# A change to a kernel

A Trainium2 kernel in raw Bass. Each change is traced through the code before it is run; then its result is given, and at the end why.

## The inputs

From the reference program:

~~~python
D_MODEL = 1024
BATCH = 1
SEQ = 512
DEPTH = 1
CTX_LEN = 256
GRID_W = 64
N_MIXERS = 2
EPS = 1e-6
N_MOD = 6
HG_EXPAND = 128
HG_HEADS = D_MODEL // HG_EXPAND
HG_DV = D_MODEL // HG_HEADS
HG_CHUNK = 64
N_HG_PROJ = 5
POOL_WINDOWS = (2, 4, 8, 16)
POOL_GROUPS = len(POOL_WINDOWS)
POOL_GDIM = D_MODEL // POOL_GROUPS
N_EXPERTS = 16
N_EXPERT_GROUPS = 4
EXPERTS_PER_GROUP = N_EXPERTS // N_EXPERT_GROUPS
TOP_K = 2
D_EXPERT = 256
DEPTH_2 = 2
CHUNK = 64
N_CONV_LAYERS = (DEPTH_2 + 1) // 2
N_GDN_LAYERS = DEPTH_2 // 2
CONV_WIDTH = 3
GDN_HEADS = 8
GDN_HEAD_DIM = D_MODEL // GDN_HEADS
GDN_QK_DIM = GDN_HEADS * GDN_HEAD_DIM
GDN_V_DIM = GDN_HEADS * GDN_HEAD_DIM
GDN_CONV_WIDTH = 4
GDN_IN_DIM = 2 * GDN_QK_DIM + 2 * GDN_V_DIM + 2 * GDN_HEADS
N_GROUPS = 8
EXPERTS_PER_GROUP_2 = 8
N_EXPERTS_2 = N_GROUPS * EXPERTS_PER_GROUP_2
D_EXPERT_2 = D_MODEL // 4
D_SHARED = D_MODEL // 2
MOE_BLOCK = 128
NORM_EPS = 1e-6
_drawn_inputs = setup_inputs
def setup_inputs(seed=0):
    out = dict(first_inputs(seed))
    for name, value in second_inputs(seed + 1).items():
        if name != "x":
            out[name + "_2"] = value
    return out
def setup_inputs(seed=0):
    import zlib
    import numpy as np
    out = dict(_drawn_inputs(seed))
    spreads = {}
    factors = {'ctx': 27.267,
     'c_ctx': 6.793,
     'hg_lb_bwd': 2.975,
     'gdn_norm_w_2': 14.11,
     'moe_group_b_2': 5.052,
     'moe_expert_b_2': 5.57,
     'hg_lb_fwd': 4.157}
    for name, (base, spread) in spreads.items():
        noise = np.random.default_rng([zlib.crc32(name.encode()), seed]).standard_normal(out[name].shape)
        drawn = base * np.exp(spread * noise) if base else spread * noise
        out[name] = __import__('jax').numpy.asarray(drawn.astype(out[name].dtype))
    for name, factor in factors.items():
        out[name] = (out[name] * factor).astype(out[name].dtype)
    return out
~~~

## The kernel

This version passes the check below. Parts that the changes do not touch are left out, as marked.

~~~python
F = 1024
NTOK = 512
NCTX = 256
EPS = 1e-6
class Dry:
    def __getattr__(self, name):
        return lambda *a, **k: self
    def __enter__(self):
        return self
    def __exit__(self, *a):
        return False
    def __gt__(self, other):
        return self
class Line:
    def __init__(self, name, sem, marks):
        self.name, self.sem, self.marks = name, sem, marks
    def begin(self, e):
        self.e, self.n, self.passed = e, 0, {}
    def mark(self, *label):
        self.n += 1
        if label:
            self.marks[label] = (self.sem, self.n)
        return self.sem, 1
    def here(self):
        return (self.sem, self.n)
    def end(self, name):
        self.marks["end", name, self.name] = self.here()
    def wait_ge(self, *marks):
        for m in marks:
            if m is not None and m[1] > self.passed.get(m[0], 0):
                self.e.wait_ge(m[0], m[1])
                self.passed[m[0]] = m[1]
    def skip(self, before):
        if before:
            self.e.wait_ge(self.sem, before)
        if self.n > before:
            self.e.sem_inc(self.sem, self.n - before)
class Arrive:
    def __init__(self, sem, marks):
        self.sem, self.marks, self.n = sem, marks, 0
    def next(self, *label):
        self.n += 1
        if label:
            self.marks[label] = (self.sem, 16 * self.n)
        return self.sem, 16
    def skip(self, e, before):
        if before:
            e.wait_ge(self.sem, 16 * before)
        if self.n > before:
            e.sem_inc(self.sem, 16 * (self.n - before))
class Turn:
    def __init__(self, which, held):
        self.which, self.held, self.n = list(which), held, 0
    def take(self, done):
        i = self.which[self.n % len(self.which)]
        self.n += 1
        before, self.held[i] = self.held.get(i), done
        return i, before
def program(nc, I, out):
# ... lines 60 to 71 left out
    def sb(name, shape, dt=f32):
        return ctx.enter_context(nc.sbuf_tensor(name, shape, dt))
    def sem(name):
        return ctx.enter_context(nc.semaphore(name))
    RINGN = 8
    second = {}
    AR0 = RINGN * 2048
    for at_, n in ((2048, 2 * 2048), (6 * 2048 + 1024, 1024), (AR0 + 30976, 1024), (2 * 2048, 2 * 2048), (4 * 2048, 4 * 2048), (AR0 + 23040, 2048), (AR0 + 29184, 512), *((AR0 + o, 4096) for o in (6144, 8192, 12288, 16384, 18432, 20480, 27136)),
                   *((AR0 + o, 6144) for o in (0, 17408, 23552))):
        with nc.sbuf_tensor(f"before{at_}", [128, at_], f32):
            with nc.sbuf_tensor(f"second{at_}", [128, n], f32r) as second[at_]:
                pass
    ring = sb("ring", [128, RINGN * 2048])
    ar = sb("arena", [128, 32256])
    ident, ones, triS, b64 = (sb(n, [128, 128]) for n in ("ident", "ones", "triS", "b64"))
    trib, onesb = (sb(n, [128, 128], bf16) for n in ("trib", "onesb"))
    mf = sb("mf", [128, 128])
    mfi, mbi = sb("mfi", [128, 128], i32), sb("mbi", [128, 128], i32)
    mbc, mbsc, idc = (sb(n, [128, 64]) for n in ("mbc", "mbsc", "idc"))
    levc = [sb(f"lev{n}", [128, 64]) for n in (8, 16, 32, 64)]
    smask = sb("smask", [128, 768])
    iota = sb("iota", [128, 128])
    thr = sb("thr", [128, 24])
    epsc = sb("epsc", [128, 2])
    tok1 = sb("tok1", [128, 4])
    tile128 = sb("tile128", [128, 4])
    wrt = sb("wrt", [128, 584])
    cols = sb("cols", [128, 512])
    sc = sb("sc", [128, 24])
    mod1 = sb("mod1", [128, 96])
    mod2 = sb("mod2", [128, 96])
    nrm = sb("nrm", [128, 64])
# ... lines 104 to 110 stand in the diff
        for s in shape:
            n *= s
        v = ar[:, off:off + n]
        if len(shape) == 1:
            return v
        names = "abcd"[:len(shape)]
        return v.rearrange(f"p ({' '.join(names)}) -> p {' '.join(names)}", **dict(zip(names, shape)))
# ... lines 118 to 121 left out
    marks, bank_of, slot_of, pair_of = {}, {}, {}, {}
    state = {}
# ... lines 124 to 130 stand in the diff
    d_comb = [sem(f"d_comb{i}") for i in range(8)]
    d_over = [[sem(f"d_over{j}_{i}") for i in range(n)] for j, n in enumerate((8, 8, 8))]
    def at(*label):
        m = marks.get(label)
        if m is None and not state["dry"]:
            raise KeyError(label)
        return m
    def fresh(dry):
        state.clear()
        state["dry"] = dry
        state["slots"], state["banks"], state["pairs"] = {}, {}, {}
        state["ring"] = {i: Arrive(s, marks) for i, s in enumerate(d_ring + d_more)}
        state["d"] = {n: Arrive(s, marks) for n, s in d_sem.items()}
        state["comb"] = [Arrive(s, marks) for s in d_comb]
        state["over"] = [[Arrive(s, marks) for s in row] for row in d_over]
    def D(name):
        return state["d"][name]
    def banks(*which):
        return Turn(which, state["banks"])
    def slots(*which):
        return Turn(which, state["slots"])
# ... lines 152 to 155 left out
    def take(turn, *label, done=None):
        bank_of[label], before = turn.take(done or ("ev", *label))
        if before:
            P.wait_ge(at(*before))
# ... lines 160 to 166 left out
    def tr(o, i):
        return P.e.transpose(o, i, ident[:, :])
# ... lines 169 to 202 left out
        G.e.memset(o, v).then_inc(*G.mark(*label))
    def sel(o, i, pattern, base, cm, *label, op=ALU.is_ge, fillv=0.0):
# ... lines 205 to 211 stand in the diff
        a = ring[:, s * 2048:s * 2048 + n] if s < RINGN else spare[:, 0:n] if s == SPARE else view(EXTRA[s], n)
        return a.rearrange("p (k n) -> p k n", k=k)
    def load(turn, src, k, done, *label, n=2048):
        slot_of[label], before = turn.take(done)
        if before:
            S.wait_ge(at(*before))
        S.e.dma_start(unit(*label, k=k, n=n), src).then_inc(*state["ring"][slot_of[label]].next("ld", *label))
# ... lines 219 to 225 left out
    def high(done, *label):
        pair_of[label], before = state["pairs"]["turn"].take(done)
        A.wait_ge(at("ld", *label), at(*before) if before else None)
        act(pair(*label)[0], unit(*label), ACT.Copy, "hi", *label)
    def low(*label):
        hi, lo = pair(*label)
# ... lines 232 to 234 left out
        hi, lo = pair(*label)
# ... lines 236 to 243 left out
    xl = view(20480, 4, F)
    xc = view(24576, 2, F)
# ... lines 246 to 277 left out
    xn_d = nc.dram_tensor("xn_d", (NTOK, F), f32, kind="Internal").ap()
# ... lines 279 to 313 left out
        G.e.iota(ioti, pattern=[[1, 128]], base=0, channel_multiplier=0).then_inc(*G.mark())
# ... lines 315 to 324 left out
    MODS = [(I["w_mod"][0], 0, 2, colA[:, BM:BM + 48], m1)]
    MODS += [(I["ada_w_2"][i], 1, 1, colB[:, 48 * i:48 * i + 48], m2[i].unsqueeze(2)) for i in range(2)]
# ... lines 327 to 335 stand in the diff
        w, g, r = unit("mod", n, k=2), n // 4, n % 4
        late = g >= LATE
        rep_ = crep_late if late else crep[MODS[n // 24][1]]
        if late:
            b = take(state["late"], "modb", g, done=("ev", "mod", g)) if r == 0 else bank("modb", g)
        else:
            b = PS[:, 3, :]
            P.wait_ge(at("ev", "mod", g - 1) if r == 0 and g else None)
        P.wait_ge(at("ld", "mod", n), at("crep late") if late else at("crep"))
        for k in range(2):
            for j in range(4):
                i = mm(b[32 * j:32 * j + 32, 0:256], rep_[:, 2 * r + k, :], w[:, k, 256 * j:256 * j + 256], r == 0 and k == 0, r == 3 and k == 1)
        i.then_inc(*P.mark("ps", "mod", n))
    def mod_turn_pe(g, turn):
        b = take(turn, "modt", g)
        P.wait_ge(at("ev", "mod", g))
        for f in range(2):
            i = tr(b[:, f * 128:(f + 1) * 128], mod_rows(g)[:, f * 128:(f + 1) * 128])
        i.then_inc(*P.mark("ps", "modt", g))
    def mod_ac(n):
        g = n // 4
        if n % 4 == 3:
            late = g >= LATE
            A.wait_ge(at("ps", "mod", n), at("ps", "modt", g - 2) if 1 < g < LATE else None)
            act(mod_rows(g), bank("modb", g)[:, 0:256] if late else PS[:, 3, 0:256], ACT.Copy, "ev", "mod", g)
    def mod_ve(g):
        _, _, nv, bias, dest = MODS[g // 6]
        c = slice(8 * (g % 6), 8 * (g % 6) + 8)
        V.wait_ge(at("ps", "modt", g))
        tt(dest[:, c, :].rearrange("p (j f) v -> p f j v", f=2), bank("modt", g)[:, 0:256].rearrange("p (f j v) -> p f j v", j=4, v=32)[:, :, :, 0:nv],
           bc(bias[:, c].rearrange("p (j f) -> p f j", f=2).unsqueeze(3), 2, 4, nv), ALU.add, "ev", "modt", g)
    def ab(dst, g, mod, ch, *label):
        stt(dst[:, 0:8], mod[:, 8 * ch + 8:8 * ch + 16], 1.0, g, ALU.add, ALU.mult)
        cp(dst[:, 8:16], mod[:, 8 * ch:8 * ch + 8], *label)
    def first_sp():
        S.e.dma_start(xc, I["ctx"][0].rearrange("(t p) d -> p t d", p=128)).then_inc(*D("xc").next("ld", "xc"))
        S.e.dma_start(xl, I["x"][0].rearrange("(t p) d -> p t d", p=128)).then_inc(*D("xl").next("ld", "xl"))
        S.wait_ge(at("stage0"))
        for j, r, src in STAGED:
            S.e.dma_start(stage[r:r + src.shape[0], j, :], src).then_inc(*D("stage").next("ld", "stage"))
        turn = slots(*range(8))
        for n in range(8):
            mod_sp(n, turn)
        S.wait_ge(at("ld", "mod", 6))
        load2(slots(1), cols_of(w_in, F), "v", 0)
        S.wait_ge(at("ld", "mod", 7))
        turn = slots(2, 3, 17, 18)
# ... lines 383 to 385 left out
        for o, src in ROWS:
            S.e.dma_start(o, src.partition_broadcast(128)).then_inc(*D("rows").next("ld", "rows"))
    def first_pe():
        turn = state["all"] = banks(0, 1, 2, 4, 5, 6, 7)
# ... lines 390 to 461 left out
        turn = slots(1, 0)
# ... lines 463 to 465 left out
        turn = state["all"]
# ... lines 467 to 545 left out
    def value_gp():
# ... lines 547 to 549 left out
        for ne, c_, p in ((16, 64, 128),):
            o = y_ds[ne][ne * c_:, :]
            G.e.dma_start(o.rearrange("(t p) d -> p t d", p=p), bc(zrow[0:p].unsqueeze(1), o.shape[0] // p, F)).then_inc(*D("zero").next("zero"))
# ... lines 553 to 570 left out
    hs = small[:, 96:128].rearrange("p (t h) -> p t h", h=8)
    hraw = {key: ring[:, o:o + 1024].rearrange("p (k n) -> p k n", k=8)
            for key, o in ((0, 2048), ("q", 3072), (1, 6 * 2048))}
# ... lines 574 to 583 stand in the diff
        S.e.dma_start(hraw[key], w_in[:, c0:c0 + 128].rearrange("(k p) n -> p k n", p=128)).then_inc(*D(f"z{key}" if key != "q" else "zq").next("ld", "h", key, h))
    def ahead_sp(it):
        h, d = it // 2, it % 2
# ... lines 587 to 589 left out
    def hgrn_sp():
# ... lines 591 to 593 left out
        turn = slots(0, SPARE, 4)
        state["slots"][4] = ("ps", "v", 3, 2)
        for n in range(12, 15):
            mod_sp(n, turn)
        ahead_sp(0)
        ahead_sp(1)
        for it in range(16):
            if it == 14:
# ... lines 602 to 608 stand in the diff
        h, d = it // 2, it % 2
        b = take(state["zl"], "zl", it)
        hi, lo = h2p[7]
# ... lines 612 to 627 left out
        hi, lo = h2p[5]
# ... lines 629 to 634 left out
    def scores_pe(it):
        d, i_ = it % 2, it % 2
        turn = state["body"]
        ba, bb = take(turn, "kda", it), take(turn, "kdb", it)
        P.wait_ge(at("ve", it))
        for t in range(6):
            i = tr((ba if t < 4 else bb)[:, (t % 4) * 128:(t % 4) * 128 + 128], kd[i_][:, t * 128:(t + 1) * 128])
# ... lines 642 to 651 left out
    def states_pe(it):
        h, d = it // 2, it % 2
        for s0 in (0, 4):
            b = take(state["body"], "kv", it, s0)
            P.wait_ge(at("ev", "kda", it), at("ev", "kdb", it))
            for x_, t in enumerate(state_order(d)[s0:s0 + 4]):
                i = mm(b[:, x_ * 128:(x_ + 1) * 128], kdT[:, t, :], v[:, t, 128 * h:128 * h + 128], True, True)
            i.then_inc(*P.mark("ps", "kv", it, s0))
    def outputs_pe(it):
        h, d, i_ = it // 2, it % 2, it % 2
        b = take(state["body"], "o", it)
# ... lines 663 to 667 left out
        i.then_inc(*P.mark("ps", "o", it))
    def state_order(d):
# ... lines 670 to 676 stand in the diff
            pass
        for half in range(2):
# ... lines 679 to 682 left out
        for it in range(16):
            Z = proj_pe(it + 2) if it < 14 else iter(())
# ... lines 685 to 696 stand in the diff
            next(Z, None)
            mods_pe(ms[1:2])
            states_pe(it)
            next(Z, None)
            mods_pe(ms[2:3])
# ... lines 702 to 705 left out
            mods_pe(ms[3:4])
        P.end("hgrn")
    def split_ac(key, it, slot):
# ... lines 709 to 712 left out
        elif key == "q":
# ... lines 714 to 764 left out
    def hgrn_ac():
# ... lines 766 to 770 left out
        for it in range(16):
# ... lines 772 to 781 left out
                squares_ac(it - 1)
            if it % 2 and it < 13:
# ... lines 784 to 793 stand in the diff
    def split_ve(key, it, slot):
        h = it // 2
        label = ("hq", h) if key == "q" else ("h", it)
        V.wait_ge(at("ld", "h", key, h), at("hi", *label))
        hi, lo = h2p[slot]
# ... lines 799 to 843 left out
    def scores_ve(it):
        d = it % 2
        V.wait_ge(at("ps", "sc", it), V.here())
        V.e.copy_predicated(scT[d], bc((mfi, mbi)[d][:, :].unsqueeze(1), 4, 128), bank("sc", it).rearrange("p (t c) -> p t c", c=128)).then_inc(*V.mark("ev", "sc", it))
    def states_ve(it):
# ... lines 849 to 852 left out
        before = None
        for s0 in (0, 4):
# ... lines 855 to 857 left out
            for x_, t in enumerate(some):
# ... lines 859 to 864 left out
                else:
                    stt(dst, before, dec[i][:, t:t + 1], kv, ALU.mult, ALU.add, *label)
                before = dst
# ... lines 868 to 872 left out
    def hgrn_ve():
# ... lines 874 to 880 left out
        for it in range(16):
            E = elem_ve(it + 1) if it < 15 else iter(())
            next(E, None)
# ... lines 884 to 898 stand in the diff
                split_ve((it + 3) % 2, it + 3, 7)
            if it == 14:
# ... lines 901 to 910 left out
        for it in range(16):
            elem_gp(it)
    def transposed2_pe(src, name, turn, stage):
        bs = [take(turn, name, k) for k in range(8)]
        for t in range(4):
            P.wait_ge(at("xn", stage, t))
            for k in range(8):
                i = tr(bs[k][:, t * 128:(t + 1) * 128], src[:, t, k * 128:(k + 1) * 128])
# ... lines 919 to 939 left out
    def row_gp(col, diag, name, *before):
        G.wait_ge(*before)
# ... lines 942 to 953 left out
        hi, lo = pair(name, u)
# ... lines 955 to 991 left out
    def gate_sp():
        turn = slots(0, 1)
# ... lines 994 to 996 left out
        S.wait_ge(at("ps", "g", 3, 1))
        S.e.dma_start(x, I["x"][0].rearrange("(t p) d -> p t d", p=128)).then_inc(*D("x").next("ld", "x"))
        turn = slots(2, 3, 0)
# ... lines 1000 to 1011 left out
        turn = state["all"]
# ... lines 1013 to 1094 left out
    def gate_gp():
        G.end("hgrn")
        meet(G, "hgrn")
        row_gp(m1[:, 16:24, 0], view(10240, F), "g1row", at("gts"))
        G.wait_ge(G.here())
        mixed_gp({0: ABS1[:, 32:48], 1: abn[0][1]}, "ab_d", "abp")
    def mixed_gp(mods, out_, in_):
        for i, a in mods.items():
            G.e.dma_start(ab_d[i].rearrange("s (k p) -> p s k", p=128), a.rearrange("p (s k) -> p s k", k=8),
                          allow_slow_non_contiguous=True).then_inc(*D("ab_d").next(out_))
        G.wait_ge(at(out_))
        for i in mods:
            G.e.dma_start(abm[i].rearrange("p (s k) -> p s k", k=8), ab_d[i].rearrange("s (p k) -> p s k", p=128),
# ... lines 1108 to 1114 stand in the diff
    AT = [view(22528 + 256 * i, 2, 128) for i in range(2)]
    YB = [view(23040 + 1024 * i, F) for i in range(2)]
    YP = [second[AR0 + 23040][:, 1024 * i:1024 * i + 1024] for i in range(2)]
    WT = second[AR0 + 29184][:, :]
    GROW, DIAG = view(25088, F), view(26112, F)
# ... lines 1120 to 1122 left out
    FROW = view(27136, F)
    YG = [view(16384 + 1024 * t, F) for t in range(4)]
    def square(src, c, *label):
        act(DIAG, src, ACT.Square, accum_out=rs[:, c:c + 1])
        rsqrt(rs[:, c:c + 1], F, *label)
    def norm_x(name, t):
        A.wait_ge(at("sq2", name, t))
        act(XN[:, t, :], x[:, t, :], ACT.Copy, "xn", name, t, scale=rs[:, 4 + t:5 + t])
    def norm_mixed_ve(name, t):
        V.wait_ge(at("sq2", name, t))
        ts(XN[:, t, :].rearrange("q (k p) -> q k p", k=8), x[:, t, :].rearrange("q (p k) -> q k p", k=8), rs[:, 4 + t:5 + t], None, ALU.mult, None, "xn", name, t)
    def norm_x_ve(name, t):
        V.wait_ge(at("sq2", name, t))
# ... lines 1136 to 1142 left out
    def tiles_ac(name, first, after):
        for i in range(6):
            if i < 4:
                first(i)
            if 1 <= i <= 4:
                after(i - 1)
            if i >= 2:
                norm_x(name, i - 2)
    def again_ac(name, t):
        A.wait_ge(at("x", name, t))
        square(x[:, t, :], 4 + t, "sq2", name, t)
# ... lines 1154 to 1263 left out
    MO = [Moe(0, "h", 16, abm[0], (I["moe_w_gate"][0], I["moe_w_up"][0], I["moe_w_down"][0]), None, m1[:, 40:48, 0], [I["router_w"]])]
# ... lines 1265 to 1280 left out
    def overflow(m, line, count, body, *arrivals):
        def rest(j):
            body(m.NS + j)
            if j + 1 < m.NV:
                maybe(line, count > m.G_ * (j + 1), lambda: rest(j + 1), *arrivals)
        j0 = m.NP - m.NS
        maybe(line, count > m.G_ * j0, lambda: rest(j0), *arrivals)
    def router_sp(m):
        if m.i:
            S.wait_ge(at("ps", "L", m.i - 1))
        c = 0
        for src in m.router:
            n = src.shape[1]
            S.e.dma_start(m.wr[:, :, c:c + n], src.rearrange("(p k) n -> p k n", p=128), allow_slow_non_contiguous=True).then_inc(*D(f"router{m.i}").next("router", m.i))
            c += n
    def moe_load(m, turn, n, ws, hs_=None):
# ... lines 1297 to 1302 left out
    def extra_load(m, turn, n, ws):
        S.wait_ge(at("ei", m.i))
        for w in ws:
            for h in range(m.G_):
                src, j = None, m.G_ * (n - m.NS) + h
                if not state["dry"]:
                    e = S.e.value_load(m.eii[0:1, j:j + 1], min_val=0, max_val=m.NE - 1)
# ... lines 1310 to 1313 left out
    def moe_load_more(m, turn, n, count):
        apart = {(0, 0): 8, (0, 1): 11, (1, 0): 13} if m.shared and n == m.NS else {}
        if apart:
            state["slots"][13] = ("ps", "sd", m.i, 3, 1)
        for w in range(3):
            for h in range(m.G_):
                j = m.G_ * (n - m.NS) + h
                wt, k = m.weights[w], (8, 8, 2)[w]
                mine = slots(apart[w, h]) if (w, h) in apart else turn
                arrive = state["ring"][mine.which[mine.n % len(mine.which)]]
                def fetch():
                    src = None
                    if not state["dry"]:
                        e = S.e.value_load(m.eii[0:1, j:j + 1], min_val=0, max_val=m.NE - 1)
                        src = wt[bass.ds(e, 1)].rearrange("a (p k) n -> p (a k) n", p=128)
                    load(mine, src, k, done_with(m, n, w), "m", m.i, n, w, h)
                if h:
                    maybe(S, count > j, fetch, arrive)
                else:
                    fetch()
# ... lines 1334 to 1341 left out
        load(slots((11, 8)[j]), m.shared[2][256 * j:256 * j + 256, :].rearrange("(k p) n -> p k n", p=128), 2, ("ps", "sd", m.i, 3, 1), "sd", m.i, j)
    def expert_sp(m, turn, n, w, h):
# ... lines 1344 to 1350 stand in the diff
            expert_sp(m, turn, 0, w, h)
        for q in range(2):
# ... lines 1353 to 1355 left out
        S.wait_ge(at("xn_d", m.i), at("ps", "h2T", m.i, 3, 1))
# ... lines 1357 to 1362 left out
            expert_sp(m, turn, 1, 1, h)
    def moe_sp(m, turn):
# ... lines 1365 to 1370 stand in the diff
            S.wait_ge(at("xn_d", m.i), at("ps", "h2T", m.i, 3, 1))
            moe_load(m, slots(9, 10), 0, (2,))
            moe_load(m, slots(17, 18), 2, (0,))
            moe_load(m, slots(8), 2, (1,), (0,))
            moe_load(m, turn, 2, (1,), (1,))
        for n in range(m.NP):
            if m.shared and 2 <= n <= 5:
                piece_sp(m, n + 2)
            if m.shared and n in (6, 8):
                if n == 6:
                    state["slots"][11] = ("tokf2", m.i)
                else:
                    state["slots"][8] = ("ps", "sh", m.i, 1, 1, 1)
                shared_down_sp(m, n // 8)
            if n > 1 or n and m.shared:
                moe_load(m, turn, n - 1, (2,))
            if (0 if m.shared else 1) < n < m.NP - 1:
                moe_load(m, turn, n + 1, (0, 1))
        count = count_of(m, S)
# ... lines 1390 to 1403 stand in the diff
    def turn_pe(m, n):
        turn = state["units"]
# ... lines 1406 to 1412 stand in the diff
        b2 = take(turn, "gu", m.i, n, 0), take(turn, "gu", m.i, n, 1)
        P.wait_ge(at("ev", "ta", m.i, n), at("ev", "tb", m.i, n))
        for w, b in enumerate(b2):
            P.wait_ge(*(at("ld", "m", m.i, n, w, h) for h in range(m.G_)))
            us = [unit("m", m.i, n, w, h) for h in range(m.G_)]
            for k in range(8):
                for h in range(m.G_):
                    i = mm(b[m.hs2[h], 0:256], XGT[n % 2][:, k, m.C * h:m.C * h + m.W], us[h][:, k, :], k == 0, k == 7)
# ... lines 1421 to 1423 left out
    def hidden_pe(m, n):
        b = take(state["units"], "hid", m.i, n)
        P.wait_ge(at("ev", "gu", m.i, n, 1))
        for f in range(2):
            i = tr(b[:, f * 128:(f + 1) * 128], AA[n % 2][:, f * 128:(f + 1) * 128])
        i.then_inc(*P.mark("ps", "hid", m.i, n))
    def down_pe(m, n):
        turn = state["units"]
        b2 = take(turn, "down", m.i, n, 0), take(turn, "down", m.i, n, 1)
        P.wait_ge(at("ev", "hid", m.i, n), *(at("ld", "m", m.i, n, 2, h) for h in range(m.G_)))
        us = [unit("m", m.i, n, 2, h, k=2) for h in range(m.G_)]
        for f, b in enumerate(b2):
            for k in range(2):
                for h in range(m.G_):
# ... lines 1438 to 1448 left out
        turn = state["side"]
# ... lines 1450 to 1471 left out
    def prep_pe(m):
        b = take(state["all"], "crow", m.i)
        P.wait_ge(at("bb", m.i), at("router", m.i))
# ... lines 1475 to 1477 left out
    def prep_ve(m, step):
        if step == 0:
            V.wait_ge(at("ld", "abp late" if m.i == 2 else "abp"))
# ... lines 1481 to 1523 left out
    def moe_pe(m):
        some, state["units"], state["side"] = banks(*range(7)), *((banks(*range(5), 7), banks(5, 6)) if m.shared else (banks(*range(6)), banks(6, 7)))
        take(banks(7), "L", m.i)
        for t in range(4):
            b2 = take(some, "h2T", m.i, t, 0), take(some, "h2T", m.i, t, 1)
            P.wait_ge(at("xn", m.before, t))
# ... lines 1530 to 1536 left out
        more = shared_pe(m) if m.shared else iter(())
# ... lines 1538 to 1573 left out
        count = count_of(m, P)
# ... lines 1575 to 1637 left out
    def steps(n):
        for _ in range(n):
            yield
# ... lines 1641 to 1654 left out
    def unit_of(m):
# ... lines 1656 to 1658 left out
        V.e.tensor_single_scalar(hi, hi, m.G_ - 1, ALU.bitwise_and).then_inc(*V.mark())
# ... lines 1660 to 1767 left out
    def more_places_ve(m, step):
# ... lines 1769 to 1782 left out
        elif step == 1:
            pp, ee, oo, bb, ff = m.pp, m.ee, m.oo, m.bb, m.ff
# ... lines 1785 to 1816 left out
    def moe_ve(m):
# ... lines 1818 to 1820 left out
        more = shared_ve(m) if m.shared else iter(())
# ... lines 1822 to 1850 left out
        count = count_of(m, V)
# ... lines 1852 to 1896 left out
    def down_ac(m, n):
        if m.shared:
            for f in range(2):
                A.wait_ge(at("ps", "down" if f else "down0", m.i, n), at("ps", "cm", m.i, n - 1, 3, 1) if n else at("ev", "share", m.i), at("ev", "share2", m.i) if n >= m.NS else None)
# ... lines 1901 to 1903 left out
        A.e.dma_start(m.y_d[128 * n:128 * n + 128, :], YB[n % 2]).then_inc(*D(f"y{n % 2}").next("y", m.i, n))
# ... lines 1905 to 1912 left out
    def h2T_ac(m, t):
        A.wait_ge(at("xn", m.before, t))
        A.e.dma_start(xn_d[128 * t:128 * t + 128, :], XN[:, t, :]).then_inc(*D(f"xn_d{m.i}").next("xn_d", m.i))
        A.wait_ge(at("ps", "h2T", m.i, t, 1))
        act(H2T[:, 4:8, t * 128:(t + 1) * 128], bank("h2T", m.i, t, 1).rearrange("p (k s) -> p k s", s=128), ACT.Copy, "ev", "h2T", m.i, t, 1)
    def moe_ac(m):
        A.wait_ge(at("ld", "abp late" if m.i == 2 else "abp"))
# ... lines 1920 to 1930 left out
        more = shared_ac(m) if m.shared else iter(())
# ... lines 1932 to 1934 left out
        for n in range(m.NP):
            gate_up_ac(m, n)
            for _ in range(4 * (n == 0) + side_steps(n)):
                next(more, None)
            if n == m.NP - 1:
                for _ in more:
                    pass
                tables()
            if m.shared is None and n + 1 < m.NP:
# ... lines 1944 to 1946 left out
            if m.shared and n + 1 < m.NP:
# ... lines 1948 to 1952 left out
        count = count_of(m, A)
        down_ac(m, m.NP - 1)
# ... lines 1955 to 1959 left out
        overflow(m, A, count, one, D("y0"), D("y1"))
# ... lines 1961 to 1968 left out
        for t in range(4):
            if t < 3:
# ... lines 1971 to 1983 stand in the diff
        G.wait_ge(at(*m.after))
        fill(m.M[:, 4:5], 0.0, "mz", m.i)
        for o in XG:
            fill(o, 0.0, "zx", m.i)
        if m.i == 0:
            G.wait_ge(at("sq2", m.before, 3))
            row_gp(m.gate_col, DIAG, ("row", m.i))
        for n in range(m.NP):
            gather_gp(m, n)
            if n == 5 and m.shared:
                G.wait_ge(at("sq2", m.before, 3), at("ps", "gu", m.i, 1, 1))
# ... lines 1995 to 1997 left out
        count = count_of(m, G)
        overflow(m, G, count, lambda n: gather_gp(m, n))
        if m.shared:
            fill(RTY[:, 0:1], 0.0, "passed", m.i)
            if m.i == 1:
                G.wait_ge(at("ps", "cm", m.i, m.NB - 1, 0, 0))
                fill(crep_late, 0.0)
                gcp(crep_late[:, :, 0], sc[:, 16:24], "crep late")
# ... lines 2006 to 2010 left out
        for i in range(8):
            G.e.indirect_dma_start(
                out=m.ybuf[i], out_offset=None, in_=m.y_d, in_offset=bass.IndirectOffsetOnAxis(ap=m.yi[:, i // 2, i % 2:i % 2 + 1], axis=0),
# ... lines 2014 to 2017 left out
    y2 = part(8192), part(12288)
# ... lines 2019 to 2031 left out
        turn = slots(0, 1, 2, 3)
# ... lines 2033 to 2038 left out
        turn = state["all"]
# ... lines 2040 to 2057 left out
    def conv_ve():
        low("cv", 0)
        transposed2_ve(hc2, "c0", abn[0][0], H2T)
        for n in weights_of(CVS, lambda w: low(*w)):
# ... lines 2062 to 2064 left out
            for f in range(2):
# ... lines 2066 to 2073 left out
                elif s == 0:
                    V.wait_ge(at("ps", "cv", n, f))
                    tt(y, y, b, ALU.mult, "ev", "cv", n, f)
                    V.wait_ge(at("hi", "y2", ft))
# ... lines 2078 to 2088 left out
    def conv_ac():
        A.wait_ge(at("ps", "down", 0, MO[0].NB - 1))
# ... lines 2091 to 2135 left out
    tl, rtl = Place(ar, 30720, 32256), Place(ring, 3 * 2048, 8 * 2048)
    GR, RR = tl(512), tl(512)
    osq = view(30720, 8, 128)
    baT, ba = tl(128), tl(4, 16)
# ... lines 2140 to 2158 left out
    graw = [ring[:, 1024 * i:1024 * i + 1024].rearrange("p (k n) -> p k n", k=8) for i in range(2)]
    gparts = [[second[2048][:, 2048 * i + 1024 * m:2048 * i + 1024 * m + 1024].rearrange("p (k n) -> p k n", k=8) for m in range(2)] for i in range(2)]
    def tile_of(j):
        s, h = GW[j]
# ... lines 2163 to 2169 stand in the diff
        P.end("gdn")
        meet(P, "gdn")
        state["all"] = banks(3, 4, 5, 6, 7)
        U = units_pe()
        next(U)
        b = take(state["all"], "ba")
# ... lines 2176 to 2180 left out
        i.then_inc(*P.mark("ps", "ba"))
        return U
    def gates_pe():
        turn = state["all"]
        yield
        b = take(turn, "bat")
        P.wait_ge(at("ev", "ba"))
        tr(b[:, 0:128], baT).then_inc(*P.mark("ps", "bat"))
        for g in range(LATE, 18):
            mod_turn_pe(g, turn)
# ... lines 2191 to 2194 left out
        for x_, (m, src) in enumerate(((mf, gg), (b64, gg), (ident, beta))):
            o = b[:, 32 * x_:32 * x_ + 32].rearrange("p (t c i) -> p t c i", c=2, i=4)
            for c in range(2):
# ... lines 2198 to 2204 stand in the diff
        V.wait_ge(at("ps", "cm", 1, MO[1].NB - 1, 3, 1), at("passed", 1), V.here())
        V.e.memset(WBA[:, :, 16:32], 0.0).then_inc(*V.mark("wba0"))
# ... lines 2207 to 2210 left out
    def gates_ve():
        V.wait_ge(at("ps", "ba"))
        cp(baT, bank("ba")[:, 0:128], "ev", "ba")
        yield
        V.wait_ge(at("ps", "bat"))
        cp(ba, bank("bat")[:, 0:128].rearrange("p (t n) -> p t n", n=32)[:, :, 0:16], "ev", "bat")
        tt(gg, ba[:, :, 8:16], bc(ROWV["dt"].unsqueeze(1), 4, 8), ALU.add, "gg0")
# ... lines 2218 to 2227 left out
        for g in range(LATE, 18):
            mod_ve(g)
        mods_used_ve(1, 1, "gts late")
# ... lines 2231 to 2233 left out
        places = lambda x_: b[:, 32 * x_:32 * x_ + 32].rearrange("p (n i) -> p n i", i=4)
        cp(gcP, places(0))
        tt(gkP, places(1), gcP, ALU.subtract)
        cp(beP, places(2), "ev", "gc")
# ... lines 2238 to 2244 stand in the diff
        yield
    def gates_first_ac():
        A.wait_ge(at("x", "m1", 3))
        A.e.dma_start(x_d.rearrange("(t p) d -> p t d", p=128), x).then_inc(*D("x_d").next("x_d"))
# ... lines 2249 to 2252 left out
    def gates_ac():
        yield
        A.wait_ge(at("ev", "bat"))
        act(beta, ba[:, :, 0:8], ACT.Exp, "be", scale=-1.0)
# ... lines 2257 to 2267 left out
    def gates_gp():
        G.end("gdn")
        meet(G, "gdn")
        G.wait_ge(at("gts late"))
        mixed_gp({2: abn[1][1]}, "ab_d late", "abp late")
# ... lines 2273 to 2302 left out
    def heads_sp():
        for j, (s, h) in enumerate(GW):
            S.wait_ge(at("lo", "gw", j - 2) if j > 1 else at(*state["slots"][0]))
            c0 = F * s + 128 * h
            S.e.dma_start(graw[j % 2], wi[:, c0:c0 + 128].rearrange("(k p) n -> p k n", p=128)).then_inc(*D(f"z{j % 2}").next("ld", "gw", j))
# ... lines 2308 to 2354 left out
        turn, T = state["sol"], Ts[i % 2]
# ... lines 2356 to 2424 left out
        hi, lo = gparts[j % 2]
# ... lines 2426 to 2514 left out
    def high_unit(j):
        A.wait_ge(at("ld", "gw", j), at("ps", "pre", j - 2) if j > 1 else at(*state["before gdn"][j]))
# ... lines 2517 to 2624 left out
        hi, lo = pair("go", u)
# ... lines 2626 to 2661 left out
        turn = state["all"] = banks(4, 5, 6, 7, 0, 1, 2, 3)
# ... lines 2663 to 2735 left out
    def chunks_ac():
# ... lines 2737 to 2759 left out
        add_rows_ac("go", "g", MO[2])
# ... lines 2761 to 2767 left out
    def gdn_sp():
        S.e.dma_start(WBA[:, :, 0:16], wi[:, 4096:4112].rearrange("(k p) n -> p k n", p=128), allow_slow_non_contiguous=True).then_inc(*D("wba").next("ld", "wba"))
        state["before gdn"] = [state["slots"][s_] for s_ in (1, 2)]
# ... lines 2771 to 2774 left out
        S.wait_ge(*(at("end", "heads", o) for o in ("pe", "ve", "ac", "gp")))
        state["slots"][3] = None
        turn = slots(3, 0)
        for u in range(1, 4):
            load2(turn, cols_of(w_out, 256 * u), "go", u)
        S.wait_ge(at("lo", "oT2", 1, 3))
        S.e.dma_start(x, x_d.rearrange("(t p) d -> p t d", p=128)).then_inc(*D("x2").next("ld", "x2"))
        state["slots"].update({s_: ("ps", "rc", 7, 1) for s_ in (1, 2)})
        state["slots"].update({s_: ("ps", "go", 3, 1) for s_ in (4, 5, 6, 7)})
    def sync(e):
        S.begin(e)
        first_sp()
        router_sp(MO[0])
        value_sp()
# ... lines 2789 to 2799 stand in the diff
        value_pe()
        hgrn_pe()
        gate_pe()
        moe_pe(MO[0])
        conv_pe()
        moe_pe(MO[1])
        heads_pe()
        chunks_pe()
        moe_pe(MO[2])
    def vector(e):
# ... lines 2810 to 2815 left out
        moe_ve(MO[0])
        conv_ve()
        moe_ve(MO[1])
        heads_ve()
        chunks_ve()
        moe_ve(MO[2])
    def scalar(e):
# ... lines 2823 to 2828 left out
        moe_ac(MO[0])
        conv_ac()
        moe_ac(MO[1])
        heads_ac()
        chunks_ac()
        moe_ac(MO[2])
        e.wait_ge(d_sem["out"], 16 * D("out").n)
    def gpsimd(e):
# ... lines 2837 to 2841 left out
        moe_gp(MO[0])
        conv_gp()
        moe_gp(MO[1])
        heads_gp()
        chunks_gp()
        moe_gp(MO[2])
    fresh(True)
    for engine in (sync, tensor, vector, scalar, gpsimd):
# ... lines 2850 to 2864 left out
def kernel(**inputs):
    import numpy as np
# ... lines 2867 to 2873 stand in the diff
        arrays[f"in_{name}"] = a
        aps[name] = nc.dram_tensor(f"in_{name}", a.shape, mybir.dt.from_np(a.dtype), kind="ExternalInput").ap()
    out = nc.dram_tensor("out_0", (1, NTOK, F), mybir.dt.float32, kind="ExternalOutput").ap()
# ... lines 2877 to 2879 left out
~~~

## The check

Each version is built for the chip and then run in the instruction-level simulator with its race detector on. The run must end, and the outputs must be finite and agree with the reference within bounds. A version can fail by a data race, a semaphore race, a deadlock, NaN or inf, wrong values, a read of memory that it has not written, or a refusal by the build. The simulator fills memory that was never written with NaN and refuses most reads of bytes that still belong to an earlier tile.

## Change 1, to the kernel above

~~~diff
--- before.py
+++ after.py
@@ -104,7 +104,7 @@
     small = sb("small", [128, 256])
     lbc = sb("lbc", [128, 80])
     vec = sb("vec", [128, 432])
-    spare = sb("spare", [128, 2048])
+    spare = sb("spare", [128, 3072])
     PS = ctx.enter_context(nc.psum_tensor("PS", [128, 8, 512], f32))
     def view(off, *shape):
         n = 1
@@ -124,7 +124,7 @@
     P, V, A, G = (Line(n, sem(n + "_done"), marks) for n in ("pe", "ve", "ac", "gp"))
     S = Line("sp", None, marks)
     d_ring = [sem(f"d_ring{i}") for i in range(8)]
-    d_more = [sem(f"d_more{i}") for i in range(12)]
+    d_more = [sem(f"d_more{i}") for i in range(13)]
     names_of_loads = ("xc", "xl", "stage", "rows", "z0", "z1", "zq", "x", "wba", "x2", "router0", "router1", "router2",
                       "xn_d0", "xn_d1", "xn_d2", "y0", "y1", "xg0", "xg1", "xg2", "x_d", "out", "zero", "ab_d", "abp")
     d_sem = {n: sem("d_" + n) for n in names_of_loads}
@@ -205,7 +205,7 @@
         G.wait_ge(G.here())
         G.e.affine_select(out=o, in_=i, pattern=pattern, compare_op=op, fill=fillv,
                           base=base, channel_multiplier=cm).then_inc(*G.mark(*label))
-    EXTRA = {8: 14336, 9: 4096, 10: 6144, 11: 29768, 12: 23040, 13: 27136, 14: 25088, 15: 14336, 16: 15360, 17: 8192, 18: 10240}
+    EXTRA = {8: 14336, 9: 4096, 10: 6144, 11: 29768, 12: 23040, 13: 27136, 14: 25088, 15: 14336, 16: 15360, 17: 8192, 18: 10240, 20: 17408}
     SPARE = 19
     def unit(*label, k=8, n=2048):
         s = slot_of.get(label, 0)
@@ -327,9 +327,9 @@
     def mod_sp(n, turn):
         c, r = 1024 * (n % 24 // 4), 256 * (n % 4)
         load(turn, MODS[n // 24][0][r:r + 256, c:c + 1024].rearrange("(k p) n -> p k n", p=128), 2, ("ps", "mod", n), "mod", n)
-    LATE = 15
+    LATE = 16
     crep_late = view(28928, 8, 32)
-    mrows_late = [view(29952 + 256 * i, 256) for i in range(3)]
+    mrows_late = [view(29952 + 256 * i, 256) for i in range(2)]
     def mod_rows(g):
         return mrows_late[g - LATE] if g >= LATE else mrows[g % 2]
     def mod_pe(n):
@@ -574,10 +574,11 @@
     h2p = {s_: [second[4 * 2048][:, (s_ - 4) * 2048 + 1024 * i:(s_ - 4) * 2048 + 1024 * i + 1024].rearrange("p (k n) -> p k n", k=8)
                 for i in range(2)] for s_ in (5, 7)}
     MODS_OF = [[] for _ in range(16)]
-    MODS_OF[0] = [15]
-    for it, n in enumerate((4, 2, 2, 4, 4, 4, 2, 2, 4, 4, 4, 2, 2, 4)):
-        MODS_OF[it + 1] = [MODS_OF[it][-1] + 1 + j for j in range(n)]
-    ENDS = [ms[-1] // 4 if ms and ms[-1] % 4 == 3 else None for ms in MODS_OF]
+    n = 15
+    for it, places in enumerate(("23", "0123", "0123", "01", "23", "0123", "0123", "0123", "01", "23", "0123", "0123", "0123", "0123", "012")):
+        MODS_OF[it] = [n + places.index(q) if q in places else None for q in "0123"]
+        n += len(places)
+    ENDS = [next((n // 4 for n in ms if n and n % 4 == 3), None) for ms in MODS_OF]
     def half_sp(key, h, done):
         c0 = {"q": 0, 0: 2 * F, 1: 3 * F}[key] + 128 * h
         S.wait_ge(at(*done))
@@ -602,7 +603,8 @@
                 state["slots"].update({s_: ("ps", "z", 15) for s_ in (1, 2, 3)})
                 load2(slots(1), cols_of(w_in, 4 * F), "g", 0)
             for n in MODS_OF[it]:
-                mod_sp(n, turn)
+                if n:
+                    mod_sp(n, turn)
             if it < 12:
                 ahead_sp(it + 2)
     def proj_pe(it):
@@ -670,7 +672,10 @@
         return [0, 1, 2, 3, 4] if d == 0 else [1, 0, 5, 4, 3]
     def mods_pe(ns):
         for n in ns:
-            mod_pe(n)
+            if n:
+                mod_pe(n)
+            if n and n > 12 and n % 4 == 0:
+                mod_turn_pe(n // 4 - 1, state["body"])
     def hgrn_pe():
         state["q"], state["zl"], state["z"], state["body"] = banks(0), banks(1), banks(2), banks(*range(4, 8))
         for _ in proj_pe(0):
@@ -685,12 +690,10 @@
             ms = MODS_OF[it]
             scores_pe(it)
             if it == 15:
-                mod_turn_pe(14, state["body"])
-                state["banks"][3] = ("ev", "mod", 14)
+                mod_turn_pe(15, state["body"])
+                state["banks"][3] = ("ev", "mod", 15)
                 state["all"] = banks(*ALL)
                 gated_half_pe(hg2, "g", 0, 0, state["all"], latent)
-            elif it and ENDS[it - 1]:
-                mod_turn_pe(ENDS[it - 1], state["body"])
             mods_pe(ms[0:1])
             if it % 2 and it < 14:
                 q_pe((it + 1) // 2, 1)
@@ -784,10 +787,10 @@
                 split_ac("q", it + 3, 5)
             next(E, None)
             if it == 14:
-                state["pairs"]["turn"] = Turn((1, 0), {0: ("ps", "mod", 59), 1: ("ps", "z", 15)})
+                state["pairs"]["turn"] = Turn((1, 0), {0: ("ps", "mod", 63), 1: ("ps", "z", 15)})
                 high(("ps", "g", 0, 1), "g", 0)
-            for n in MODS_OF[it]:
-                mod_ac(n)
+            if ENDS[it]:
+                mod_ac(4 * ENDS[it] + 3)
             if it < 13:
                 split_ac((it + 3) % 2, it + 3, 7)
         squares_ac(15)
@@ -884,15 +887,15 @@
             if it:
                 output_ve(it - 1)
             turned_ve(it)
-            scores_ve(it)
             if 1 <= it < 15 and ENDS[it - 1]:
                 mod_ve(ENDS[it - 1])
+            scores_ve(it)
             if it % 2 == 0 and 2 <= it <= 12:
                 split_ve("q", it + 2, 5)
             next(E, None)
             states_ve(it)
             if it == 15:
-                mod_ve(14)
+                mod_ve(15)
                 low("g", 1)
             next(E, None)
             if it < 13:
@@ -1108,7 +1111,7 @@
                           allow_slow_non_contiguous=True).then_inc(*D("abp").next("ld", in_))
     XN, H2T = view(4096, 4, F), view(8192, 8, 512)
     RT0 = 12288
-    XG = [view(16384 + 1024 * i, F) for i in range(3)]
+    XG = [view(16384, F), spare[:, 2048:3072]]
     XGT = [view(19456 + 1024 * i, 8, 128) for i in range(2)]
     SG = [view(21504 + 256 * i, 256) for i in range(2)]
     AA = [view(22016 + 256 * i, 256) for i in range(2)]
@@ -1344,7 +1347,7 @@
         load(turn, m.weights[w][m.G_ * n + h].rearrange("(p k) n -> p k n", p=128), 8, done_with(m, n, w), "m", m.i, n, w, h)
     def begin_sp(m, turn):
         free = ("ps", "cv", 11, 1) if m.i == 1 else ("ps", "rc", 7, 1)
-        state["slots"].update({12: free, 13: free, 14: ("sq2", m.before, 3), 15: m.after, 16: m.after, 9: None, 10: None})
+        state["slots"].update({12: free, 13: free, 20: ("lo", "y2", 7) if m.i == 1 else m.after, 14: ("sq2", m.before, 3), 15: m.after, 16: m.after, 9: None, 10: None})
         expert_sp(m, slots(12), 0, 0, 0)
         expert_sp(m, slots(13), 0, 0, 1)
         for w, h in ((0, 2), (0, 3), (1, 0), (1, 1)):
@@ -1365,6 +1368,7 @@
         if m.shared:
             begin_sp(m, turn)
         else:
+            state["slots"][20] = m.after
             moe_load(m, turn, 0, (0, 1))
             moe_load(m, turn, 1, (0, 1))
             state["slots"].update({8: m.after, 9: None, 10: None, 17: ("ps", "L", m.i), 18: ("ps", "L", m.i)})
@@ -1390,14 +1394,17 @@
         moe_load(m, turn, m.NP - 1, (2,))
         if m.i < 2:
             router_sp(MO[m.i + 1])
-        overflow(m, S, count, lambda n: moe_load_more(m, turn, n, count), *(state["ring"][i] for i in (*range(8), SPARE, *((8, 11, 13) if m.shared else ()))))
+        more = slots(*range(8))
+        overflow(m, S, count, lambda n: moe_load_more(m, more, n, count), *(state["ring"][i] for i in (*range(8), *((8, 11, 13) if m.shared else ()))))
         if m.i == 2:
             for t in range(4):
                 S.wait_ge(at("x", "m2", t))
                 S.e.dma_start(out[0, t * 128:(t + 1) * 128, :], x[:, t, :]).then_inc(*D("out").next("out"))
         elif m.shared:
-            for n in range(4 * LATE, 72):
-                mod_sp(n, turn)
+            if m.i == 1:
+                turn = slots(17, 18, SPARE)
+                for n in range(4 * LATE, 72):
+                    mod_sp(n, turn)
             S.wait_ge(at("ps", "cm", m.i, m.NB - 1, 3, 1))
         else:
             S.wait_ge(at("comb", m.i, 7))
@@ -1406,7 +1413,7 @@
         ba, bb = take(turn, "ta", m.i, n), take(turn, "tb", m.i, n)
         P.wait_ge(at("xg", m.i, n))
         for k in range(8):
-            i = tr((ba, bb)[k // 4][:, (k % 4) * 128:(k % 4) * 128 + 128], XG[n % 3][:, k * 128:(k + 1) * 128])
+            i = tr((ba, bb)[k // 4][:, (k % 4) * 128:(k % 4) * 128 + 128], XG[n % 2][:, k * 128:(k + 1) * 128])
         i.then_inc(*P.mark("ps", "turn", m.i, n))
     def gate_up_pe(m, n, between=None):
         turn = state["units"]
@@ -1971,13 +1978,13 @@
                 first(t + 1)
             if m.i == 1:
                 again_ac(name, t)
-                if t:
-                    mod_ac(4 * (LATE + t) - 1)
+                if t > 1:
+                    mod_ac(4 * (LATE + t - 1) - 1)
     def gather_gp(m, n):
-        d = D(f"xg{n % 3}") if n < m.NP else state["over"][m.i][n - m.NS]
-        G.wait_ge(at("idx" if n < m.NS else "idx2", m.i), at("xn_d", m.i), at("zx", m.i), at("ps", "turn", m.i, n - 3) if n > 2 else None)
+        d = D(f"xg{n % 2}") if n < m.NP else state["over"][m.i][n - m.NS]
+        G.wait_ge(at("idx" if n < m.NS else "idx2", m.i), at("xn_d", m.i), at("zx", m.i), at("ps", "turn", m.i, n - 2) if n > 1 else None)
         G.e.indirect_dma_start(
-            out=XG[n % 3][0:m.G_ * m.C], out_offset=None, in_=xn_d,
+            out=XG[n % 2][0:m.G_ * m.C], out_offset=None, in_=xn_d,
             in_offset=bass.IndirectOffsetOnAxis(ap=m.idx[0:m.G_ * m.C, n:n + 1], axis=0),
             bounds_check=NTOK - 1, oob_is_err=False).then_inc(*d.next("xg", m.i, n))
     def moe_gp(m):
@@ -2163,7 +2170,7 @@
         return Ts[h % 2][h // 4][s]
     def gates_first_pe():
         turn = state["all"]
-        state["late"] = banks(5, 6, 7)
+        state["late"] = banks(5, 6)
         for n in range(4 * LATE, 72):
             mod_pe(n)
         transposed2_pe(XN, "hG", turn, "m1")
@@ -2198,7 +2205,7 @@
                 for g, hv in enumerate(HV):
                     i = mm(o[hv, :, c, :], m[:, 64 * c:64 * c + 64], src[:, :, 4 * g:4 * g + 4], True, True)
         i.then_inc(*P.mark("ps", "gc"))
-        yield from steps(4)
+        yield from steps(8)
         prep_pe(MO[2])
         yield
     def gates_first_ve():
@@ -2238,7 +2245,7 @@
         yield
         V.wait_ge(at("egc"))
         tt(egP, egP, beP, ALU.mult)
-        yield from steps(3)
+        yield from steps(6)
         prep_ve(MO[2], 0)
         yield
         prep_ve(MO[2], 1)
@@ -2789,11 +2796,11 @@
         hgrn_sp()
         gate_sp()
         state["slots"].update({s: ("ps", "wo", 3, 1) for s in (4, 5, 6, 7)})
-        moe_sp(MO[0], slots(SPARE, 4, 5, 6, 7, 0, 1, 2, 3))
+        moe_sp(MO[0], slots(SPARE, 20, 4, 5, 6, 7, 0, 1, 2, 3))
         conv_sp()
-        moe_sp(MO[1], slots(SPARE, 0, 1, 2, 3, 4, 5, 6, 7))
+        moe_sp(MO[1], slots(SPARE, 20, 0, 1, 2, 3, 4, 5, 6, 7))
         gdn_sp()
-        moe_sp(MO[2], slots(SPARE, 1, 2, 3, 0, 4, 5, 6, 7))
+        moe_sp(MO[2], slots(SPARE, 1, 2, 3, 0, 4, 5, 6, 7, 20))
     def tensor(e):
         P.begin(e)
         first_pe()
@@ -2867,7 +2874,7 @@
     import concourse.bacc as bacc
     from concourse import mybir
     from concourse.bass_utils import run_bass_kernel_spmd
-    nc = bacc.Bacc("TRN2", target_bir_lowering=False, num_devices=1, dynamic_dma_scratch_size=8192)
+    nc = bacc.Bacc("TRN2", target_bir_lowering=False, num_devices=1, dynamic_dma_scratch_size=4096)
     arrays, aps = {}, {}
     for name in _INS:
         a = np.ascontiguousarray(inputs[name])
~~~

### Trace

1. Hunks in order.
 - `spare` goes from 2048 to 3072 words.
 - `d_more` goes from 12 to 13 semaphores.
 - `EXTRA` gains slot 20 at arena 17408.
 - `LATE` goes 15 to 16, with two `mrows_late`.
 - `MODS_OF`/`ENDS` are rebuilt with `None` holes. `hgrn_sp` skips the holes, and `mods_pe` skips them and issues `mod_turn_pe` itself.
 - Iteration 15 uses group 15 on bank 3. The pair wait names mod 63. A runs one `mod_ac` per ended group. V runs `mod_ve` before `scores_ve`.
 - `XG` becomes two buffers, the second at `spare[:, 2048:3072]`, with its semaphores and waits modulo 2.
 - Slot 20 gets holders in `begin_sp` and `moe_sp`. Overflow loads use a new turn over ring slots 0 to 7. Late mods load into 17, 18, SPARE.
 - Late banks are 5 and 6. Step counts go 4 to 8 and 3 to 6. The MoE turns gain slot 20. DMA scratch is 4096.

2. Space. `spare` grows 1024 words, which is 4096 bytes per partition. `dynamic_dma_scratch_size` falls from 8192 to 4096. If scratch is counted per partition, the sum is unchanged from the passing kernel. `d_ring + d_more` is 8 + 13 = 21 entries, indices 0 to 20, so `state["ring"][20]` exists.

3. Does the smaller scratch stop a GpSimd DMA? The slow pattern in `mixed_gp` moves 2048 single words. The Trainium skill (DMA page) gives 16-byte descriptors and rings over 16 partitions, so 4096 bytes hold about 256 per engine, against about 129 for one such DMA. One fits. Two back to back make about 258, and the skill does not say how a full ring is handled. A small doubt remains.

4. Count the schedule. The lengths are 2,4,4,2,2,4,4,4,2,2,4,4,4,4,3, a sum of 49, from n = 15 to 63. Iteration 0 is `[None, None, 15, 16]`, iteration 1 is 17 to 20, iteration 3 is 25, 26, iteration 4 is 27, 28 in the last two places, and iteration 14 is 61, 62, 63. `ENDS` is 3,4,5,None,6,7,8,9,None,10,11,12,13,14,15,None. Groups 3 to 15 each end once.

5. Does each group get its transpose and evacuation once? `mods_pe` issues `mod_turn_pe(n // 4 - 1)` at n = 16, 20, ..., 60, giving groups 3 to 14. Iteration 15 issues 15. V takes `ENDS[it - 1]` for it = 1 to 14, groups 3 to 14, then `mod_ve(15)`. A runs `mod_ac(4 * ENDS[it] + 3)` for 15, 19, ..., 63. The counts agree.

6. Can PE hang in the last place of an iteration? `mod_pe(16)` waits for `("ev", "mod", 3)`, which A sets in iteration 0 after `("ps", "mod", 15)`, issued one place earlier. `mod_ac` for g also waits for transpose g - 2: for g = 15 that is 13, issued with n = 56 in iteration 12. The tail `split_ac` of A stands after `mod_ac`, so a later load does not hold this evacuation. Parts of A's iteration are left out.

7. Can `split_ac("q", it + 3, 5)`, which precedes `mod_ac`, need an SP load behind a PE wait? The load lines of `ahead_sp` are left out. Were that load in SP's next iteration, the old schedule would hang too: at it = 3 its load 27 waited for mod 24, which waited for ev mod 5 behind the same split. So it is issued no later than SP's own iteration. There the fourth load waits for n - 3, for example 32 for 29, in place 0 of PE, where r is 1 and no evacuation is needed. No cycle appears.

8. Bank rotation. Transpose g holds a body bank until `mod_ve`. In the next iteration the visible PE takes are `kda`, `kdb`, perhaps one for scores, then `kv`. The fourth needs the evacuation. V now does `mod_ve` after `turned_ve` and before `scores_ve`, so it depends only on earlier PE work.

9. Iteration 15 has the transpose before `gated_half_pe`, while `mod_ve(15)` follows `states_ve(15)`. One more transpose than before shifts which bank it holds. If `gated_half_pe` took that bank before `states_pe(15)`, PE and V would wait on each other. `ALL` and the takes are left out. Bank 3 is prepared with ev mod 15, from A in iteration 14. This stays a question.

10. Mod slots in HGRN rotate 0, SPARE, 4: 61 to SPARE, 62 to 4, 63 to 0. The pair wait on `("ps", "mod", 63)` covers all three, since PE completes matmuls in order.

11. `XG` with two buffers. Gather 0 and 1 have no turn wait, gather 2 waits for turn 0, gather 3 for turn 1, gather NP for NP - 2. Each `n % 2` matches in `turn_pe` and `gather_gp`, and `xg0`/`xg1` alternate. `fill` loops over both `XG` tiles before `("zx", m.i)`. Slot SPARE reads `spare[:, 0:n]` with n at most 2048, so it never touches 2048 to 3071.

12. Slot 20 covers 17408 to 19455, exactly the old `XG[1]` and `XG[2]`; `XG[0]` ends at 17408 and `XGT` begins at 19456. For MoE 0 and 2 the holder is `m.after`, the mark that guarded the zero fill of those bytes. `YG` also overlies it, but its use comes in the combining stage, after PE has consumed the static experts, and overflow avoids slot 20. For MoE 1 the holder is `("lo", "y2", 7)`, earlier than `m.after`; the conv buffers are left out, so this is the least proven access.

13. Overflow with eight slots. A shared later unit has 4 + 4 + 4 loads; the ninth waits for the user of the first gate weights, which needs only the first four. The first unit has three apart and nine here, with the same result. Arrivals list 0 to 7 plus 8, 11, 13, matching the slots used.

14. Late mods. 64 to 71 use 17 (8192), 18 (10240), SPARE. Those arena slots overlie `H2T`. SP reaches them after the last static expert loads, while the shared pieces end near n = 5 to 8. `hG` transposes stand after `mod_pe(71)` in PE, so its evacuations do not overwrite unread weights. `mod_ac` at t = 2 and 3 names 67 and 71, the ends of groups 16 and 17, and `banks(5, 6)` gives each its own bank. `mrows_late[g - 16]` has indices 0 and 1.

15. Step counts. P moves `prep_pe(MO[2])` four yields later, V three. P waits for `("bb", 2)` from V, and a later P makes that easier. V's answer to the `crow` row comes in hidden steps. Whether both generators are drained in time is not visible.

16. Weighing: the schedule counts, gather parity, semaphore indices and space all close. The riskiest new access is slot 20 in MoE 1, closed by `20: ("lo", "y2", 7) if m.i == 1 else m.after` as far as printed. The bank shift in iteration 15 and the moved preparation are possible hangs with no printed proof. The forecast is a pass.

Verdict before the run: it passes the check (chance of passing: 71 in 100).

### Result

The version passed the check. It also gave the right result on a Trainium2 chip.

## Why change 1 passed

A near version failed with a data race:

~~~text
RaceCondition: Single-core race (core 0)
WRITE(arena) without proper synchronization with prior op WRITE(arena) that updates d_more12 to 432, but this WRITE only waited on d_more12 >= 416. The prior op is SDMA packets on HWDGE queue of SP (qSPDynamicHW) engines 0,1,2,3,4,5,6,7,8,9,10,11,12,13,14,15 (#425 on engine 0).
Prior Instruction I-3485 :  SP DMACopy out=[dt.float32@arena_set+17408:[[32256, 128], [1024, 2], [1, 1024]]] in=[dt.float32@in_ada_w_2_set+11014144:[[6144, 128], [786432, 2], [1, 1024]]] queue=qSPDynamicHW mode=Copy oob_is_err=True cce_op=AluOpType.bypass single_packet=False ant_dge_precooked=True  update:S[d_more12]+=16
[cut]
~~~

From that version to this one:

~~~diff
--- before.py
+++ after.py
@@ -1403,5 +1403,5 @@
         elif m.shared:
             if m.i == 1:
-                turn = slots(17, 18, SPARE, 20)
+                turn = slots(17, 18, SPARE)
                 for n in range(4 * LATE, 72):
                     mod_sp(n, turn)
~~~

It holds because the late modulation loads use `turn = slots(17, 18, SPARE)`. Slots 17 and 18 are arena 8192 to 12287, and `SPARE` is outside the arena. Slot 20 is 17408 to 19455, which `YG = [view(16384 + 1024 * t, F) for t in range(4)]` also covers as `YG[1]` and `YG[2]`.

The near version added 20 to that turn, so 64, 65, 66 and 67 went to 17, 18, SPARE and 20. The message's source offset 11014144 with row pitch 6144 is row 1792, column 4096. That is layer 1, row 768, column block 4, hence n = 67, writing arena+17408. It is the 27th arrival on `d_more12` (432).

The later arena write waited only for 416, the 26th arrival, which is the slot's previous load. The message cuts off before naming that write. It is likely a write into the combining stage's `YG` tiles, ordered after the expert weights but not after a mod load that SP issues late. The rule comes from the message and the code: a writer must be ordered after the latest DMA arrival on bytes it reuses, for example by its own wait or through an engine that waited for it. With slot 20 absent from the late turn, its last arrival before combining is an expert load.

The trace in hindsight. The forecast was right. The deciding facts are split: step 12 notes that `YG` overlies slot 20 and that "overflow avoids slot 20", and step 14 lists "17 (8192), 18 (10240), SPARE". Neither joins them, so the reason the late turn must omit 20 was not stated. Step 14 tested those slots only against `H2T` and the `hG` evacuations. The passing run and chip result settle the doubts of step 3 (two slow DMAs against the 4096 scratch), step 9 (bank in iteration 15), step 12 (slot 20 in MoE 1) and step 15 (drained generators) for this build. Steps 6, 7, 9, 12 and 15 rested partly on left-out lines; step 2 left open whether scratch is counted per partition, which the SBUF page of the Trainium skill does in its size table.

To carry over. When a new load slot is laid over bytes that another stage also writes, check every turn that can rotate into it, above all loads issued after the last wait that the other stage makes on that slot's semaphore.
